# A change to a kernel

A Trainium2 kernel in raw Bass. Each change is traced through the code before it is run; then its result is given, and at the end why.

## The inputs

From the reference program:

~~~python
D_MODEL = 2048
BATCH = 1
SEQ = 256
DEPTH = 2
N_MIXERS = 4
WIDTH = D_MODEL
EPS = 1e-6
CONV_WIDTH = 31
HG_HEAD_DIM = 128
HG_HEADS = WIDTH // HG_HEAD_DIM
HG_CHUNK = 64
DA_HEAD_DIM = 128
DA_HEADS = WIDTH // (2 * DA_HEAD_DIM)
DA_V_DIM = 2 * DA_HEAD_DIM
ROPE_THETA = 500000.0
ROPE_DIM = DA_HEAD_DIM // 4
Q_BLOCK = 128
FN_GROUPS = 8
FN_GROUP_DIM = WIDTH // FN_GROUPS
N_CONV = len(range(0, DEPTH, N_MIXERS))
N_HGRN = len(range(1, DEPTH, N_MIXERS))
N_DIFF = len(range(2, DEPTH, N_MIXERS))
N_FNET = len(range(3, DEPTH, N_MIXERS))
DEPTH_2 = 1
NUM_MIXERS = 2
ATT_HEAD_DIM = 64
ATT_Q_HEADS = D_MODEL // ATT_HEAD_DIM
ATT_KV_HEADS = ATT_Q_HEADS // 8
ATT_GROUP = ATT_Q_HEADS // ATT_KV_HEADS
WINDOW = 128
ATT_BLOCK = WINDOW
ROPE_THETA_2 = 10000.0
QKV_WIDTH = (ATT_Q_HEADS + 2 * ATT_KV_HEADS) * ATT_HEAD_DIM
SSM_D_INNER = 2 * D_MODEL
SSM_HEAD_DIM = 64
SSM_HEADS = SSM_D_INNER // SSM_HEAD_DIM
SSM_GROUPS = 8
SSM_HEADS_PER_GROUP = SSM_HEADS // SSM_GROUPS
def setup_inputs(seed=0):
    out = dict(first_inputs(seed))
    for name, value in second_inputs(seed + 1).items():
        if name != "x":
            out[name + "_2"] = value
    return out
def setup_inputs(seed=0):
    import zlib
    import numpy as np
    out = dict(_drawn_inputs(seed))
    spreads = {}
    factors = {'conv_norm': 3.629,
     'conv_dw_b': 2.884,
     'conv_ln_g': 4.503,
     'conv_ln_b': 5.29,
     'hgrn_o_norm': 5.939,
     'mixer_norm_2': 8.0,
     'ffn_norm_2': 6.002,
     'attn_q_norm_2': 8.0,
     'attn_k_norm_2': 8.0,
     'attn_sinks_2': 41.104}
    for name, (base, spread) in spreads.items():
        noise = np.random.default_rng([zlib.crc32(name.encode()), seed]).standard_normal(out[name].shape)
        drawn = base * np.exp(spread * noise) if base else spread * noise
        out[name] = jnp.asarray(drawn.astype(out[name].dtype))
    for name, factor in factors.items():
        out[name] = (out[name] * factor).astype(out[name].dtype)
    return out
~~~

## The kernel

This version passes the check below. Parts that the changes do not touch are left out, as marked.

~~~python
from contextlib import ExitStack
import numpy as np
import concourse.bass as bass
from concourse import mybir
F32 = mybir.dt.float32
F32R = mybir.dt.float32r
I32 = mybir.dt.int32
ACT = mybir.ActivationFunctionType
ALU = mybir.AluOpType
AX = mybir.AxisListType
P = 128
D = 2048
S = 256
TB = S // P
KT = D // P
GC = 512
CK = 2
CPG = KT // CK
SLOTS = 4
EPS = 1e-6
TAPS = 31
PAD = TAPS // 2
VP = S + 2 * PAD + 2
HPG = GC // P
HD = 64
QH = D // HD
KVH = QH // 8
D_FF = 5632
FKT = D_FF // P
FJ = D_FF // GC
FCH = FKT // CK
LEVELS = [64, 32, 16, 8, 4, 2, 1]
TWO_PI = 2 * np.pi
LN_MIN = 2.0 ** -64
(R_DWB, R_LNG, R_LNB, R_NORM0, R_NORM1, R_NORM2, R_NORM3, R_F0, R_F1, R_B0, R_B1) = range(TAPS, TAPS + 11)
ROWS = TAPS + 11
class Phase:
    def __init__(self, iters, per_iter, chunk0, pair0, uses0, chunks=CPG, lead=0):
        self.chunk0, self.pair0, self.uses0 = chunk0, pair0, uses0
        assert iters == 1 or per_iter % 2 == 0
        self.uses_per = [sum(self.pair(k) == p for k in range(per_iter)) for p in range(2)]
        head = [(k, c) for cs in (range(chunks - 4), (chunks - 4, chunks - 3), (chunks - 2, chunks - 1))
                for k in range(lead) for c in cs]
        self.seq = head + [(k, c) for k in range(lead, per_iter) for c in range(chunks)]
        self.last = {k: i for i, (k, c) in enumerate(self.seq) if c == chunks - 1}
        self.chunks = chunks
        self.chunk1 = chunk0 + iters * len(self.seq)
        self.uses1 = [uses0[p] + iters * self.uses_per[p] for p in range(2)]
    def pair(self, k):
        return (self.pair0 + k) % 2
    def base(self, j):
        return self.chunk0 + j * len(self.seq)
    def done(self, j, k):
        return self.base(j) + self.last[k] + 1
    def use(self, j, k):
        return self.uses0[self.pair(k)] + j * self.uses_per[self.pair(k)] + k // 2
    def end(self, k):
        return self.last[k] + 1
def phases():
    out, chunk, pair, uses = {}, 0, 0, [0, 0]
    for name, iters, per, more in (
            ("conv_ab", 4, 2, {}), ("conv_z", 1, 4, {}), ("conv_out", 1, 4, {}), ("hgrn", 4, 4, {}),
            ("hgrn_z", 1, 4, {}), ("hgrn_out", 1, 4, {}), ("kv_q", 1, 5, {}), ("att_out", 1, 4, {"lead": 2}),
            ("gate_up", FJ, 2, {}), ("down", 1, 4, {"chunks": FCH})):
        out[name] = Phase(iters, per, chunk, pair, uses, **more)
        pair = out[name].pair(iters * per)
        chunk, uses = out[name].chunk1, out[name].uses1
    return out
def is_first(j):
    return isinstance(j, int) and j == 0
class Hooks(dict):
    def put(self, tick, step):
        self.setdefault(tick, []).append(step)
        return self
    def later(self, ticks):
        return Hooks({t - ticks: steps for t, steps in self.items() if t >= ticks})
    def with_(self, other):
        for t, steps in other.items():
            self.setdefault(t, []).extend(steps)
        return self
def build(nc, t, out):
    ph = phases()
    ctx = ExitStack()
    with ctx:
        def sb(stack, name, shape, dt=F32):
            return stack.enter_context(nc.sbuf_tensor(name, shape, dt))
        def sem(name):
            return ctx.enter_context(nc.semaphore(name))
# ... lines 89 to 91 left out
        x = sb(ctx, "x", [P, TB, D])
        h_hi = sb(ctx, "h_hi", [P, KT, S], F32R)
        h_lo = sb(ctx, "h_lo", [P, KT, S], F32R)
        fg = sb(ctx, "fg", [P, TB, GC])
        ident = sb(ctx, "ident", [P, P])
        feat = sb(ctx, "feat", [P, KT, ROWS])
        eps = sb(ctx, "eps", [P, 1])
        ssq = sb(ctx, "ssq", [P, TB, 4])
        rms = sb(ctx, "rms", [P, 2, TB])
        rs = sb(ctx, "rs", [P, 4, TB])
        none = sb(ctx, "none", [P, 2])
        mix = ExitStack()
        y_hi = sb(mix, "y_hi", [P, KT, S], F32R)
        ones = sb(mix, "ones", [P, P])
        lmask = sb(mix, "lmask", [P, len(LEVELS), P], I32)
        wmask = sb(mix, "wmask", [P, 3 * P])
        inv_freq = sb(mix, "inv_freq", [P, HD // 2])
        onorm = sb(mix, "onorm", [P, P])
        qkn = sb(mix, "qkn", [P, 2, HD])
        sinks = sb(mix, "sinks", [P, QH])
        posi = sb(mix, "posi", [P, TB], I32)
        lbt = sb(mix, "lbt", [P, 2, 2, KT])
        cs = sb(mix, "cs", [P, 2, TB, HD // 2])
        conv_s = ExitStack()
        y_lo = sb(conv_s, "y_lo", [P, KT, S], F32R)
        vpad = sb(conv_s, "vpad", [P, KT, VP])
        cy = sb(conv_s, "cy", [P, KT, S])
        szt = sb(conv_s, "szt", [P, KT, S])
        atok = sb(conv_s, "atok", [P, TB, GC])
        sg = sb(conv_s, "sg", [P, TB, GC])
        rows = cy[0:ROWS, 0:8, :].rearrange("p a b -> p (a b)")
        ln_std = sb(conv_s, "ln_std", [P, S])
        ln_rstd = sb(conv_s, "ln_rstd", [P, S])
        conv_s.close()
        hs = ExitStack()
        o_all = sb(hs, "o_all", [P, 4, TB, GC])
        qtok = sb(hs, "qtok", [P, TB, GC])
        aftok = sb(hs, "aftok", [P, TB, GC])
        abtok = sb(hs, "abtok", [P, TB, GC])
        vtok = sb(hs, "vtok", [P, TB, GC])
        sz = sb(hs, "sz", [P, TB, GC])
        qT = sb(hs, "qT", [P, HPG, S])
        kf = sb(hs, "kf", [P, HPG, S])
        kb = sb(hs, "kb", [P, HPG, S])
        Bc = sb(hs, "Bc", [P, HPG, S])
        Xc = sb(hs, "Xc", [P, HPG, S])
        E = sb(hs, "E", [P, 2, 2, HPG, S])
        ST = sb(hs, "ST", [P, 2, HPG, 2, P])
        ssh = sb(hs, "ssh", [P, 3, 2 * HPG])
        hs.close()
        yl2 = ExitStack()
        hy_lo = sb(yl2, "hy_lo", [P, KT, S], F32R)
        apad = sb(yl2, "apad", [P, 5, TB, GC])
# ... lines 145 to 153 left out
        PT = sb(yl2, "PT", [P, 2, 3 * P])
        rot = sb(yl2, "rot", [P, 2, 4, TB, HD // 2])
        ang = sb(yl2, "ang", [P, 3, TB, HD // 2])
        posf = sb(yl2, "posf", [P, TB])
        ast = sb(yl2, "ast", [P, 9, 16])
        yl2.close()
        mix.close()
        f_hi = sb(ctx, "f_hi", [P, FKT, S], F32R)
        f_lo = sb(ctx, "f_lo", [P, FKT, S], F32R)
        acc = ctx.enter_context(nc.psum_tensor("acc", [P, 2, TB, GC], F32))
        T = ctx.enter_context(nc.psum_tensor("T", [P, 4, 512], F32))
        T01 = T[:, 0:2, :]
        T23 = T[:, 2:4, :]
        raw_in = [sem(f"raw_in{s}") for s in range(SLOTS)]
        hi_ready, split_ready, chunk_used = sem("hi_ready"), sem("split_ready"), sem("chunk_used")
        pair_free = [sem("pair_free0"), sem("pair_free1")]
        small_in, table_in, x_in = sem("small_in"), sem("table_in"), [sem(f"x_in{k}") for k in range(4)]
        const_ready, feat_T, feat_ready = sem("const_ready"), sem("feat_T"), sem("feat_ready")
        lb_diff, lb_ready = sem("lb_diff"), sem("lb_ready")
        x_done = sem("x_done")
        n_sq, n_ms, n_std, n_rstd, n_T, n_hi, n_lo = (sem(f"norm_{s}") for s in ("sq", "ms", "std", "rstd", "T", "hi", "lo"))
        c_a, c_sg, c_v, c_T, c_pad, c_tap = (sem(f"conv_{s}") for s in ("a", "sg", "v", "T", "pad", "tap"))
        c_z, c_zT, c_zc, c_mean, c_d, c_sq, c_var, c_std, c_n, c_act, c_g, c_hi, c_lo = (
            sem(f"ln_{s}") for s in ("z", "zT", "zc", "mean", "d", "sq", "var", "std", "n", "act", "g", "hi", "lo"))
        g_raw, g_T, g_act, g_aff, g_D, g_E, g_G, g_mm, g_S = (
            sem(f"hgrn_{s}") for s in ("raw", "T", "act", "aff", "D", "E", "G", "mm", "S"))
        g_av, g_o, g_ss, g_std, g_on, g_z, g_y, g_yT, g_hi, g_lo = (
            sem(f"hgrn_{s}") for s in ("av", "o", "ss", "std", "on", "z", "y", "yT", "yhi", "ylo"))
        a_cs, a_ang, a_ev, a_sq, a_ss, a_std, a_rp, a_T, a_cp = (
            sem(f"att_{s}") for s in ("cs", "ang", "ev", "sq", "ss", "std", "rope", "T", "cp"))
        a_s, a_sm, a_m, a_p, a_sink, a_pt, a_ptc, a_o, a_y, a_yT, a_hi, a_lo = (
            sem(f"att_{s}") for s in ("s", "sm", "m", "p", "sink", "pt", "ptc", "o", "y", "yT", "yhi", "ylo"))
        f_g, f_y, f_T, f_h, f_l = (sem(f"ffn_{s}") for s in ("g", "y", "T", "hi", "lo"))
        out_ready, out_done = sem("out_ready"), sem("out_done")
        def rounded(ap):
            return ap.bitcast(F32)
        def flat(ap):
            return ap.rearrange("p a b -> p (a b)")
        def group_columns(k):
            return slice(k * GC, (k + 1) * GC)
        def slots(base, i):
            return base + i, i % SLOTS, base * (16 // SLOTS) + 16 * (i // SLOTS + 1)
        block = ctx.enter_context(nc.Block())
        @block.sync
        def _(sp):
# ... lines 199 to 201 left out
            def stream(name, j, source):
                base = ph[name].base(j)
                for i, (k, c) in enumerate(ph[name].seq):
                    n, slot, _ = slots(base, i)
                    W, col = source(k)
                    if not (isinstance(n, int) and n < SLOTS):
                        sp.wait_ge(split_ready, n - SLOTS + 1)
                    sp.dma_start(raw[:, slot, :, :], W[c * CK * P:(c + 1) * CK * P, bass.ds(col, GC)]
                                 .rearrange("(k p) n -> p k n", p=P)).then_inc(raw_in[slot], 16)
            W = t["conv_w_in"][0]
            ab = lambda j: stream("conv_ab", j, lambda k: (W, k * D + j * GC))
            ab(0)
            with sp.Fori(1, 4) as j:
                ab(j)
            stream("conv_z", 0, lambda k: (W, 2 * D + k * GC))
            stream("conv_out", 0, lambda k: (t["conv_w_out"][0], k * GC))
# ... lines 218 to 232 left out
        def _(pool):
            nc.gpsimd.memset(eps[:, :], EPS).then_inc(const_ready, 1)
            nc.gpsimd.memset(ones[:, :], 1.0 / D).then_inc(const_ready, 1)
            nc.gpsimd.memset(vpad[:, :, :], 0.0).then_inc(const_ready, 1)
        @block.tensor
        def _(pe):
            def transposes(dst, src, done):
                for q in range(4):
                    for tb in range(TB):
                        at = (q % 2) * S + tb * P
                        last = nc.tensor.transpose(dst[:, q // 2, at:at + P], src[:, tb, q * P:(q + 1) * P], ident[:, :])
                last.then_inc(done, 1)
            def stream(name, j, hi, lo, hooks=None, need=None):
                p = ph[name]
                base = p.base(j)
                for i, (k, c) in enumerate(p.seq):
                    n, slot, _ = slots(base, i)
                    if need is not None and k == 0:
                        need(c)
                    if c == 0 and not (isinstance(p.use(j, k), int) and p.use(j, k) == 0):
                        pe.wait_ge(pair_free[p.pair(k)], 2 * p.use(j, k))
                    pe.wait_ge(split_ready, n + 1)
                    for kk in range(CK):
                        for tb in range(TB):
                            kt = c * CK + kk
                            o, a = acc[:, p.pair(k), tb, :], slice(tb * P, (tb + 1) * P)
                            nc.tensor.matmul(o, hi[:, kt, a], w_hi[:, slot, kk, :], start=kt == 0, stop=False)
                            nc.tensor.matmul(o, hi[:, kt, a], w_lo[:, slot, kk, :], start=False, stop=False)
                            last = nc.tensor.matmul(o, lo[:, kt, a], w_hi[:, slot, kk, :], start=False,
                                                    stop=kt == p.chunks * CK - 1)
                    last.then_inc(chunk_used, 1)
                    for f in (hooks or {}).get(i, ()):
                        f()
            def x_turn(s, k, free=None):
                if s == 0:
                    pe.wait_ge(x_in[k], 16)
                else:
                    pe.wait_ge(x_done, 4 * (s - 1) + k + 1)
                if k and s:
                    pe.wait_ge(n_lo, 4 * s + k)
                elif k > 1:
                    pe.wait_ge(n_lo, k - 1)
                if free is not None:
                    pe.wait_ge(*free)
                transposes(T23 if s == 0 and k % 2 else T01, x[:, :, group_columns(k)], n_T)
            def x_turns(name, s, free):
                at = Hooks()
                for k in range(4):
                    at.put(ph[name].end(k) + (4 if ph[name].last[k] == ph[name].last.get(0, 0) + 2 else 2),
                           lambda k=k: x_turn(s, k, free if k == 0 else None))
                return at
            def normed(s):
                return lambda c: pe.wait_ge(n_lo, 4 * s + c // 2 + 1)
            pe.wait_ge(small_in, 16 * 11)
            for kt in range(KT):
                last = nc.tensor.transpose(T[:, 2 + kt // 8, (kt % 8) * ROWS:(kt % 8 + 1) * ROWS],
                                           rows[:, kt * P:(kt + 1) * P], ident[0:ROWS, 0:ROWS])
            last.then_inc(feat_T, 1)
            x_turn(0, 0)
            pe.wait_ge(feat_ready, 2)
            x_turn(0, 1)
            def v_turn(j):
                pe.wait_ge(c_v, j + 1)
                if not is_first(j):
                    pe.wait_ge(c_pad, 2 * j)
                transposes(T01, atok, c_T)
            def ab(j):
                if is_first(j):
                    stream("conv_ab", j, h_hi, h_lo, Hooks().put(0, lambda: x_turn(0, 2)).put(1, lambda: x_turn(0, 3)), normed(0))
                else:
                    stream("conv_ab", j, h_hi, h_lo, Hooks().put(4, lambda: v_turn(j - 1)))
            ab(0)
            with pe.Fori(1, 4) as j:
                ab(j)
            def z_turn(k):
                pe.wait_ge(c_z, k + 1)
                if k == 0:
                    pe.wait_ge(c_pad, 8)
                else:
                    pe.wait_ge(c_zc, 2 * k)
                transposes(T01, sg, c_zT)
            def mean(j):
                pe.wait_ge(c_tap, 4 * TAPS * (j + 1))
                for kt in range(4 * j, 4 * j + 4):
                    last = nc.tensor.matmul(T[:, 2, 0:S], ones[:, :], cy[:, kt, :], start=kt == 0, stop=kt == KT - 1)
                if j == 3:
                    last.then_inc(c_mean, 1)
            def variance():
                for q in range(4):
                    pe.wait_ge(c_sq, q + 1)
                    for i in range(4):
                        last = nc.tensor.matmul(T[:, 3, 0:S], ones[:, :],
                                                (atok, sg)[q % 2].rearrange("p a (b c) -> p (a b) c", c=S)[:, i, :],
                                                start=q == 0 and i == 0, stop=q == 3 and i == 3)
                    last.then_inc(c_var, 1)
            at = Hooks().put(4, lambda: v_turn(3)).put(9, lambda: mean(0)).put(10, lambda: mean(1)).put(11, lambda: mean(2))
            for k in range(3):
                at.put(8 * k + 12, lambda k=k: z_turn(k))
            stream("conv_z", 0, h_hi, h_lo, at)
            z_turn(3)
            mean(3)
            variance()
            stream("conv_out", 0, y_hi, y_lo, x_turns("conv_out", 1, (c_zc, 8)), lambda c: pe.wait_ge(c_lo, c // 2 + 1))
            def turn(j, i, src):
                pe.wait_ge(g_raw, 4 * j + i + 1)
                if i == 2:
                    pe.wait_ge(g_act, 5 * j + 1)
                elif i == 0 and not is_first(j):
                    pe.wait_ge(g_o, 2 * j)
                transposes(T23 if i == 1 else T01, src, g_T)
            def level(j, l):
                pe.wait_ge(g_G, 9 * j + l + 1)
                if l:
                    pe.wait_ge(g_S, 9 * j + l)
                e = E[:, l % 2, :, :, :]
                for h in range(HPG):
                    for b in range(2):
# ... lines 350 to 352 left out
                        q = qT[:, h, tl] if l == 1 else e[:, 1, h, tl]
                        last = nc.tensor.matmul(o, e[:, 0, h, sl], q, start=True, stop=True)
                last.then_inc(g_mm, 1)
            def av(j):
                pe.wait_ge(g_S, 9 * j + 9)
                for h in range(HPG):
                    v = lambda s: vtok[:, s, h * P:(h + 1) * P]
                    for tb in range(TB):
                        o = T[:, tb, h * P:(h + 1) * P]
                        nc.tensor.matmul(o, ST[:, 1, h, tb, :], v(tb), start=True, stop=False)
                        last = nc.tensor.matmul(o, ST[:, 0, h, 1 - tb, :], v(1 - tb), start=False, stop=True)
                last.then_inc(g_av, 1)
            def process(j):
                at = Hooks().put(0, lambda: turn(j, 0, qtok)).put(1, lambda: turn(j, 1, aftok)).put(3, lambda: turn(j, 2, abtok))
                for l in range(9):
                    at.put(10 + 2 * l, lambda l=l: level(j, l))
                return at.put(28, lambda: av(j))
            def qaai(j):
                if is_first(j):
                    stream("hgrn", j, h_hi, h_lo, x_turns("conv_out", 1, None).later(32), normed(1))
                else:
                    stream("hgrn", j, h_hi, h_lo, process(j - 1))
# ... lines 375 to 377 left out
            def gated_turn(k):
                pe.wait_ge(g_y, k + 1)
                if k:
                    pe.wait_ge(g_lo, 2 * k)
                transposes(T23, sz, g_yT)
# ... lines 383 to 388 left out
            def k_turn():
                pe.wait_ge(a_rp, 1)
                for h in range(KVH):
                    for tb in range(TB):
                        last = nc.tensor.transpose(T[:, h // 2, (h % 2) * S + tb * P:(h % 2) * S + tb * P + P],
                                                   kdup[:, tb, h, :, :].rearrange("p a b -> p (a b)"), ident[:, :])
                last.then_inc(a_T, 1)
            def q_turn(g):
                pe.wait_ge(a_rp, g + 2)
                pe.wait_ge(a_cp, 2)
                if g:
                    pe.wait_ge(a_ptc, 8 * g)
                transposes(T01, ar, a_T)
# ... lines 402 to 412 left out
            def turn_p(g, i):
                for h in (2 * i, 2 * i + 1):
# ... lines 415 to 419 left out
                    for b in range(3):
                        last = nc.tensor.transpose(T[:, h % 2, b * P:(b + 1) * P], sm[:, h, b * P:(b + 1) * P], ident[:, :])
                    last.then_inc(a_pt, 1)
            def mix_v(g, i):
                for h in (2 * i, 2 * i + 1):
                    pe.wait_ge(a_ptc, 8 * g + h + 1)
                    v = lambda tb: kvtok[:, tb, S + g * HD:S + (g + 1) * HD]
                    o = lambda tb: T[:, 2 + tb, h * HD:(h + 1) * HD]
                    nc.tensor.matmul(o(0), PT[:, h % 2, 0:P], v(0), start=True, stop=True)
                    nc.tensor.matmul(o(1), PT[:, h % 2, P:2 * P], v(0), start=True, stop=False)
                    nc.tensor.matmul(o(1), PT[:, h % 2, 2 * P:3 * P], v(1), start=False, stop=True).then_inc(a_o, 1)
            def y_turn(g):
                pe.wait_ge(a_y, g + 1)
                transposes(T23, ay, a_yT)
# ... lines 434 to 447 left out
            def f_turn(j):
                pe.wait_ge(f_y, j + 1)
                if not is_first(j):
                    pe.wait_ge(f_l, 2 * j)
                transposes(T01, fg, f_T)
            def gu(j):
                if is_first(j):
                    stream("gate_up", j, h_hi, h_lo, x_turns("att_out", 3, None).later(32), normed(3))
                else:
                    stream("gate_up", j, h_hi, h_lo, Hooks().put(3, lambda: f_turn(j - 1)))
# ... lines 458 to 463 left out
        def _(act):
            A = nc.scalar.activation
# ... lines 466 to 481 left out
            def stream(name, j, hooks=None):
                base = ph[name].base(j)
                for i in range(len(ph[name].seq)):
                    n, slot, loads = slots(base, i)
                    act.wait_ge(raw_in[slot], loads)
                    if not (isinstance(n, int) and n < SLOTS):
                        act.wait_ge(chunk_used, n - SLOTS + 1)
                    A(w_hi[:, slot, :, :], raw[:, slot, :, :], ACT.Copy).then_inc(hi_ready, 1)
                    for f in (hooks or {}).get(i, ()):
                        f()
            def evacuate(name, j, k, norm, dst, func=ACT.Copy, done=None):
                act.wait_ge(n_rstd, norm + 1)
                act.wait_ge(chunk_used, ph[name].done(j, k))
                for tb in range(TB):
                    A(dst[:, tb, :], acc[:, ph[name].pair(k), tb, :], func, scale=rs[:, norm, tb:tb + 1]).then_inc(pair_free[ph[name].pair(k)], 1)
                nc.scalar.drain().then_inc(done, 1)
            def x_hi(s, k):
                act.wait_ge(n_T, 4 * s + k + 1)
                bank = 2 * (k % 2) if s == 0 else 0
                for q in range(4):
                    kt = 4 * k + q
                    last = A(h_hi[:, kt, :], T[:, bank + q // 2, (q % 2) * S:(q % 2 + 1) * S], ACT.Copy,
                             scale=feat[:, kt, R_NORM0 + s:R_NORM0 + s + 1])
                last.then_inc(n_hi, 1)
            def x_squares(s, k):
                if s == 0:
                    act.wait_ge(x_in[k], 16)
                else:
                    act.wait_ge(x_done, 4 * (s - 1) + k + 1)
                nc.scalar.drain()
                for tb in range(TB):
                    last = A(fg[:, tb, :], x[:, tb, group_columns(k)], ACT.Square, accum_out=ssq[:, tb, k:k + 1])
                last.then_inc(n_sq, 1)
            def x_std(s):
                if s == 0:
                    act.wait_ge(const_ready, 3)
                act.wait_ge(n_ms, s + 1)
                A(rms[:, 1, :], rms[:, 0, :], ACT.Sqrt, scale=1.0 / D, bias=eps[:, 0:1]).then_inc(n_std, 1)
            def x_norm(name, s):
                at = Hooks()
                for k in range(4):
                    e = ph[name].end(k)
                    at.put(e + 3, lambda k=k: x_squares(s, k)).put(e + 4, lambda k=k: x_hi(s, k))
                return at.put(ph[name].end(3) + 5, lambda: x_std(s))
            act.wait_ge(feat_T, 1)
            for b in range(2):
                A(feat[:, 8 * b:8 * b + 8, :].rearrange("p a b -> p (a b)"), T[:, 2 + b, 0:8 * ROWS], ACT.Copy).then_inc(feat_ready, 1)
            act.wait_ge(feat_ready, 2)
            def bounds_out():
                act.wait_ge(lb_diff, 2)
                for d in range(2):
                    A(lbt[:, d, 1, :], lbt[:, d, 0, :], ACT.Sigmoid, scale=-1.0)
                    A(lbt[:, d, 0, :], lbt[:, d, 0, :], ACT.Sigmoid).then_inc(lb_ready, 1)
            def pad_copy(j):
                act.wait_ge(c_T, j + 1)
                for b in range(2):
                    A(vpad[:, bass.ds(4 * j + 2 * b, 2), PAD:PAD + S], T[:, b, :].rearrange("p (a b) -> p a b", a=2),
                      ACT.Copy).then_inc(c_pad, 1)
            def a_out(j):
                if not is_first(j):
                    act.wait_ge(c_T, j)
                evacuate("conv_ab", j, 0, 0, atok, ACT.Copy, c_a)
            def b_out(j):
                evacuate("conv_ab", j, 1, 0, sg, ACT.Sigmoid, c_sg)
            def ab(j):
                at = Hooks()
                if is_first(j):
                    for k in range(4):
                        at.put(k, lambda k=k: x_hi(0, k)).put(4 + k // 2, lambda k=k: x_squares(0, k))
                    at.put(6, lambda: x_std(0)).put(7, tables).put(12, bounds_out)
                else:
                    at.put(2, lambda: b_out(j - 1)).put(6, lambda: pad_copy(j - 1))
                stream("conv_ab", j, at.put(10, lambda: a_out(j)))
            ab(0)
            with act.Fori(1, 4) as j:
                ab(j)
            def z_out(k):
                if k:
                    act.wait_ge(c_zT, k)
                evacuate("conv_z", 0, k, 0, sg, ACT.Silu, c_z)
            def z_copy(k):
                act.wait_ge(c_zT, k + 1)
                for b in range(2):
                    A(szt[:, 4 * k + 2 * b:4 * k + 2 * b + 2, :].rearrange("p a b -> p (a b)"), T[:, b, :],
                      ACT.Copy).then_inc(c_zc, 1)
            at = Hooks().put(2, lambda: b_out(3)).put(6, lambda: pad_copy(3))
            for k in range(3):
                at.put(8 * k + 10, lambda k=k: z_out(k)).put(8 * k + 15, lambda k=k: z_copy(k))
            stream("conv_z", 0, at)
            def layer_norm():
                z_out(3)
                z_copy(3)
                for q in range(4):
                    act.wait_ge(c_d, q + 1)
                    if q >= 2:
                        act.wait_ge(c_var, q - 1)
                    A(flat((atok, sg)[q % 2]), flat(cy[:, 4 * q:4 * q + 4, :]), ACT.Square).then_inc(c_sq, 1)
                act.wait_ge(c_var, 4)
                A(ln_std[:, :], T[:, 3, 0:S], ACT.Sqrt, bias=eps[:, 0:1]).then_inc(c_std, 1)
                for q in range(2):
                    ln_act(q)
                ln_hi(0)
            def ln_act(q):
                act.wait_ge(c_n, q + 1)
                for kt in range(4 * q, 4 * q + 4):
                    last = A(cy[:, kt, :], cy[:, kt, :], ACT.Silu, scale=feat[:, kt, R_LNG:R_LNG + 1], bias=feat[:, kt, R_LNB:R_LNB + 1])
                last.then_inc(c_act, 1)
            def ln_hi(q):
                act.wait_ge(c_g, q + 1)
                A(y_hi[:, 4 * q:4 * q + 4, :], cy[:, 4 * q:4 * q + 4, :], ACT.Copy).then_inc(c_hi, 1)
            at = Hooks().put(3, layer_norm).put(4, lambda: ln_hi(1)).put(4, lambda: ln_act(2)).put(5, lambda: ln_hi(2))
            at.put(5, lambda: ln_act(3)).put(6, lambda: ln_hi(3))
            stream("conv_out", 0, at.with_(x_norm("conv_out", 1)))
            def raw_out(j, k, dst):
                if not is_first(j):
                    if k < 3:
                        act.wait_ge(g_T, 3 * (j - 1) + k + 1)
                    else:
                        act.wait_ge(g_av, j)
                evacuate("hgrn", j, k, 1, dst, ACT.Copy, g_raw)
            def q_copy(j):
                act.wait_ge(g_T, 3 * j + 1)
                if not is_first(j):
                    act.wait_ge(g_mm, 9 * j)
                A(flat(qT[:, :, :]), flat(T01), ACT.Copy).then_inc(g_act, 1)
            def gates(j, d):
                act.wait_ge(g_T, 3 * j + 2 + d)
                if not is_first(j):
                    act.wait_ge(g_on, j)
                s = Bc[:, :, :] if d == 0 else E[:, 1, 0, :, :]
                a = (T23, T01)[d]
                A(flat(s), flat(a), ACT.Sigmoid)
                A(flat((kf, kb)[d][:, :, :]), flat(a), ACT.Sigmoid, scale=-1.0).then_inc(g_act, 1)
            def ln(j, d):
                act.wait_ge(g_aff, 2 * j + d + 1)
                s = Bc[:, :, :] if d == 0 else E[:, 1, 0, :, :]
                A(flat(s), flat(s), ACT.Ln).then_inc(g_act, 1)
            def exp(j, l):
                act.wait_ge(g_D, 8 * j + max(l, 1))
                e = E[:, l % 2, :, :, :].rearrange("p a b c -> p (a b c)")
                A(e, e, ACT.Exp).then_inc(g_E, 1)
            def take(j, l):
                act.wait_ge(g_mm, 9 * j + l + 1)
                if l == 0 and not is_first(j):
                    act.wait_ge(g_av, j)
                A(ST[:, l, :, :, :].rearrange("p a b c -> p (a b c)"), flat(T01), ACT.Copy).then_inc(g_S, 1)
            def o_out(j):
                act.wait_ge(g_av, j + 1)
                A(flat(E[:, 1, 0, :, :]), flat(T01), ACT.Copy).then_inc(g_o, 1)
                A(flat(E[:, 1, 1, :, :]), flat(T01), ACT.Square).then_inc(g_o, 1)
            def o_std(j):
                act.wait_ge(g_ss, j + 1)
                A(ssh[:, 1, :], ssh[:, 0, :], ACT.Sqrt, scale=1.0 / P, bias=eps[:, 0:1]).then_inc(g_std, 1)
            def process(j):
                at = Hooks().put(3, lambda: q_copy(j)).put(4, lambda: gates(j, 0)).put(6, lambda: gates(j, 1))
                at.put(6, lambda: ln(j, 0)).put(8, lambda: ln(j, 1)).put(10, lambda: exp(j, 0))
                for l in range(2):
                    at.put(13 + 2 * l, lambda l=l: take(j, l))
                for l in range(2, 9):
                    at.put(11 + 2 * l, lambda l=l: exp(j, l))
                return at.put(30, lambda: o_out(j)).put(31, lambda: o_std(j))
            def qaai(j):
                at = x_norm("conv_out", 1).later(32) if is_first(j) else Hooks().put(0, lambda: raw_out(j - 1, 3, vtok)).with_(process(j - 1))
                for k, dst in enumerate((qtok, aftok, abtok)):
                    at.put(8 * k + 10, lambda k=k, dst=dst: raw_out(j, k, dst))
                stream("hgrn", j, at)
# ... lines 648 to 650 left out
            def hz_out(k):
                if k:
                    act.wait_ge(g_yT, k)
                evacuate("hgrn_z", 0, k, 1, sz, ACT.Silu, g_z)
            def hz_hi(k):
                act.wait_ge(g_yT, k + 1)
                for b in range(2):
                    A(flat(y_hi[:, 4 * k + 2 * b:4 * k + 2 * b + 2, :]), T[:, 2 + b, :], ACT.Copy).then_inc(g_hi, 1)
            at = Hooks().put(0, lambda: raw_out(3, 3, vtok)).with_(process(3))
            for k in range(4):
                at.put(8 * k + 10, lambda k=k: hz_out(k)).put(8 * k + 13, lambda k=k: hz_hi(k))
            stream("hgrn_z", 0, at)
            def sines():
                act.wait_ge(a_ang, 1)
                A(cs[:, 0, :, :].rearrange("p a b -> p (a b)"), ang[:, 0, :, :].rearrange("p a b -> p (a b)"), ACT.Sin)
                A(cs[:, 1, :, :].rearrange("p a b -> p (a b)"), ang[:, 1, :, :].rearrange("p a b -> p (a b)"), ACT.Sin).then_inc(a_cs, 1)
            stream("hgrn_out", 0, at.later(32).with_(x_norm("hgrn_out", 2)).put(16, sines))
            def q_out(g):
                if g >= 0:
                    act.wait_ge(a_rp, g + 1)
                src = kvtok if g < 0 else aq
                evacuate("kv_q", 0, g + 1, 2, src, ACT.Copy, a_ev)
                w = KVH * HD if g < 0 else GC
                A(asq[:, :, 0:w], src[:, :, 0:w], ACT.Square).then_inc(a_sq, 1)
            def q_std(g):
                act.wait_ge(a_ss, g + 2)
                w = 2 * KVH if g < 0 else 16
                A(ast[:, 1, 0:w], ast[:, 0, 0:w], ACT.Sqrt, scale=1.0 / HD, bias=eps[:, 0:1]).then_inc(a_std, 1)
            def qk_copy(g):
                act.wait_ge(a_T, g + 2)
                dst = kT if g < 0 else aqT
                for b in range(2):
                    A(flat(dst[:, 2 * b:2 * b + 2, :]), T[:, b, :], ACT.Copy).then_inc(a_cp, 1)
            def exps(g, h0, h1):
                act.wait_ge(a_m, g + 1)
# ... lines 686 to 692 left out
            def p_copy(g, i):
                for h in (2 * i, 2 * i + 1):
                    act.wait_ge(a_pt, 8 * g + h + 1)
                    if 8 * g + h >= 2:
                        act.wait_ge(a_o, 8 * g + h - 1)
                    A(PT[:, h % 2, :], T[:, h % 2, 0:3 * P], ACT.Copy).then_inc(a_ptc, 1)
            def y_out_hi(g):
                act.wait_ge(a_yT, g + 1)
                for b in range(2):
                    A(flat(y_hi[:, 4 * g + 2 * b:4 * g + 2 * b + 2, :]), T[:, 2 + b, :], ACT.Copy).then_inc(a_hi, 1)
            at = Hooks()
            for g in range(-1, 4):
# ... lines 705 to 721 left out
            def g_out(j):
                if not is_first(j):
                    act.wait_ge(f_T, j)
                evacuate("gate_up", j, 0, 3, fg, ACT.Silu, f_g)
            def f_hi_out(j):
                act.wait_ge(f_T, j + 1)
                for b in range(2):
                    A(f_hi[:, bass.ds(4 * j + 2 * b, 2), :], T[:, b, :].rearrange("p (a b) -> p a b", a=2),
                      ACT.Copy).then_inc(f_h, 1)
            def gu(j):
                at = x_norm("att_out", 3).later(32) if is_first(j) else Hooks().put(5, lambda: f_hi_out(j - 1))
                stream("gate_up", j, at.put(10, lambda: g_out(j)))
# ... lines 734 to 738 left out
        def _(dve):
            V = nc.vector
            TT = nc.vector.tensor_tensor
            STT = nc.vector.scalar_tensor_tensor
            def settle():
                return nc.vector.drain()
            def stream(name, j, hooks=None):
                base = ph[name].base(j)
                for i in range(len(ph[name].seq)):
                    n, slot, _ = slots(base, i)
                    dve.wait_ge(hi_ready, n + 1)
                    TT(w_lo[:, slot, :, :], raw[:, slot, :, :], rounded(w_hi[:, slot, :, :]), ALU.subtract).then_inc(split_ready, 1)
                    for f in (hooks or {}).get(i, ()):
                        f()
            def low(dst, src, hi, done):
                TT(dst, src, rounded(hi), ALU.subtract).then_inc(done, 1)
            def x_lo(s, k):
                dve.wait_ge(n_hi, 4 * s + k + 1)
                bank = 2 * (k % 2) if s == 0 else 0
                for q in range(4):
                    kt = 4 * k + q
                    last = STT(out=h_lo[:, kt, :], in0=T[:, bank + q // 2, (q % 2) * S:(q % 2 + 1) * S],
                               scalar=feat[:, kt, R_NORM0 + s:R_NORM0 + s + 1], in1=rounded(h_hi[:, kt, :]),
                               op0=ALU.mult, op1=ALU.subtract)
                last.then_inc(n_lo, 1)
            def residual(name, k):
                dve.wait_ge(chunk_used, ph[name].done(0, k))
                for tb in range(TB):
                    TT(x[:, tb, group_columns(k)], acc[:, ph[name].pair(k), tb, :], x[:, tb, group_columns(k)],
                       ALU.add).then_inc(pair_free[ph[name].pair(k)], 1)
                settle().then_inc(out_ready if name == "down" else x_done, 1)
            def x_sums(s):
                dve.wait_ge(n_sq, 4 * (s + 1))
                V.tensor_reduce(rms[:, 0, :], ssq[:, :, :], AX.X, ALU.add).then_inc(n_ms, 1)
            def x_rstd(s):
                dve.wait_ge(n_std, s + 1)
                V.reciprocal(rs[:, s, :], rms[:, 1, :]).then_inc(n_rstd, 1)
            def x_norm(name, s):
                at = Hooks()
                for k in range(4):
                    e = ph[name].end(k)
                    at.put(e + 2, lambda k=k: residual(name, k)).put(e + 5, lambda k=k: x_lo(s, k))
                return at.put(ph[name].end(3) + 4, lambda: x_sums(s)).put(ph[name].end(3) + 6, lambda: x_rstd(s))
            def v_out(j):
                dve.wait_ge(c_a, j + 1)
                dve.wait_ge(c_sg, j + 1)
                TT(atok[:, :, :], atok[:, :, :], sg[:, :, :], ALU.mult).then_inc(c_v, 1)
            def taps(j, part, parts):
                n = 4 * TAPS
                for i in range(part * n // parts, (part + 1) * n // parts):
                    tap, q = i // 4, i % 4
                    kt = bass.ds(4 * j + q, 1)
                    y, v = flat(cy[:, kt, :]), flat(vpad[:, kt, tap:tap + S])
                    w = flat(feat[:, kt, tap:tap + 1])
                    if tap == 0:
                        if i == 0:
                            dve.wait_ge(c_pad, 2 * (j + 1))
                        V.tensor_scalar(y, v, w, flat(feat[:, kt, R_DWB:R_DWB + 1]), ALU.mult, ALU.add).then_inc(c_tap, 1)
                    else:
                        dve.wait_ge(c_tap, j * n + i - 3)
                        STT(out=y, in0=v, scalar=w, in1=y, op0=ALU.mult, op1=ALU.add).then_inc(c_tap, 1)
            def bounds_in():
                for d, (r0, r1) in enumerate(((R_F0, R_F1), (R_B0, R_B1))):
                    TT(lbt[:, d, 0, :], feat[:, :, r1], feat[:, :, r0], ALU.subtract).then_inc(lb_diff, 1)
            def ab(j, oldest):
                at = Hooks()
                if is_first(j):
                    for k in range(4):
                        at.put(k, lambda k=k: x_lo(0, k))
                    at.put(5, lambda: x_sums(0)).put(6, lambda: x_rstd(0)).put(8, bounds_in)
                else:
                    at.put(3, lambda: v_out(j - 1))
                    for c in range(8):
                        if not oldest:
                            at.put(c, lambda c=c: taps(j - 2, 8 + c, 16))
                        at.put(8 + c, lambda c=c: taps(j - 1, c, 16))
                stream("conv_ab", j, at)
            dve.wait_ge(feat_ready, 2)
            ab(0, False)
            ab(1, True)
            with dve.Fori(2, 4) as j:
                ab(j, False)
            at = Hooks().put(3, lambda: v_out(3))
            for c in range(8):
                at.put(c, lambda c=c: taps(2, 8 + c, 16))
# ... lines 824 to 826 left out
            def block_of(q):
                return cy[:, 4 * q:4 * q + 4, :]
            def layer_norm():
                settle()
# ... lines 831 to 842 left out
            def ln_gate(q):
                dve.wait_ge(c_zc, 8)
                dve.wait_ge(c_act, q + 1)
                TT(block_of(q), block_of(q), szt[:, 4 * q:4 * q + 4, :], ALU.mult).then_inc(c_g, 1)
            def ln_lo(q):
                dve.wait_ge(c_hi, q + 1)
                low(y_lo[:, 4 * q:4 * q + 4, :], block_of(q), y_hi[:, 4 * q:4 * q + 4, :], c_lo)
# ... lines 850 to 866 left out
            def scans(j):
                dve.wait_ge(g_act, 5 * j + 5)
                lf = E[:, 1, 0, :, :]
                for h in range(HPG):
                    V.tensor_tensor_scan(Bc[:, h, :], Bc[:, h, :], Bc[:, h, :], 0.0, ALU.add, ALU.bypass)
                    V.tensor_tensor_scan(Xc[:, h, 1:S], lf[:, h, 0:S - 1], lf[:, h, 0:S - 1], 0.0, ALU.add, ALU.bypass)
                V.memset(Xc[:, :, 0:1], 0.0)
                settle()
            def halves(a, c):
                v = a.rearrange("p h (b two c) -> p (h b) two c", two=2, c=c)
                return v[:, :, 0, :], v[:, :, 1, :]
            def bounds(c):
                n = HPG * S // (2 * c)
                f = halves(Bc[:, :, :], c)[0][:, :, c - 1:c]
                b = halves(Xc[:, :, :], c)[1][:, :, 0:1]
                return f.to_broadcast([P, n, c]), b.to_broadcast([P, n, c])
            def width(l):
                return P if l == 0 else LEVELS[l - 2]
# ... lines 885 to 912 left out
            def take(j, l):
                settle()
                dve.wait_ge(g_mm, 9 * j + l + 1)
                ps = flat(T01)
                V.memset(none[:, :], 0.0)
                V.copy_predicated(ST[:, 1, :, :, :].rearrange("p a b c -> p (a b) c"),
                                  lmask[:, l - 2, :].unsqueeze(1).to_broadcast([P, 8, P]),
                                  ps.rearrange("p (a c) -> p a c", c=P)).then_inc(g_S, 1)
            def o_norm(j):
                dve.wait_ge(g_o, 2 * (j + 1))
                V.tensor_reduce(ssh[:, 0, :], E[:, 1, 1, :, :].rearrange("p a (b c) -> p (a b) c", c=P), AX.X, ALU.add).then_inc(g_ss, 1)
            def o_scale(j):
                dve.wait_ge(g_std, j + 1)
# ... lines 926 to 942 left out
            def qaai(j):
                stream("hgrn", j, x_norm("conv_out", 1).later(32) if is_first(j) else process(j - 1))
# ... lines 945 to 947 left out
            def gate(k):
                dve.wait_ge(g_on, k + 1)
                dve.wait_ge(g_z, k + 1)
                TT(sz[:, :, :], sz[:, :, :], o_all[:, k, :, :], ALU.mult).then_inc(g_y, 1)
            def z_lo(k):
                for b in range(2):
                    dve.wait_ge(g_hi, 2 * k + b + 1)
                    kk = slice(4 * k + 2 * b, 4 * k + 2 * b + 2)
                    low(flat(hy_lo[:, kk, :]), T[:, 2 + b, :], flat(y_hi[:, kk, :]), g_lo)
# ... lines 957 to 990 left out
            def rotations():
                dve.wait_ge(a_cs, 1)
                H2 = HD // 2
                for w in range(2):
                    for i, (f, half) in enumerate(((0, 0), (0, 1), (1, 1), (1, 0))):
                        TT(rot[:, w, i, :, :], cs[:, f, :, :],
                           qkn[:, w, half * H2:(half + 1) * H2].unsqueeze(1).to_broadcast([P, TB, H2]), ALU.mult)
                settle()
            stream("hgrn_out", 0, at.later(32).with_(x_norm("hgrn_out", 2)).put(15, angles).put(18, rotations))
            def sums(g):
                dve.wait_ge(a_sq, g + 2)
                nh = KVH if g < 0 else 8
                V.tensor_reduce(ast[:, 0, 0:TB * nh].rearrange("p (a b) -> p a b", a=TB),
                                asq[:, :, 0:nh * HD].rearrange("p a (b c) -> p a b c", c=HD), AX.X, ALU.add).then_inc(a_ss, 1)
            def rope(g):
                dve.wait_ge(a_std, g + 2)
# ... lines 1007 to 1032 left out
            def masked(g, half):
                for h in range(4 * half, 4 * half + 4):
                    dve.wait_ge(a_s, 8 * g + h + 1)
                    if g and h == 0:
                        dve.wait_ge(a_pt, 8 * g)
                    STT(out=sm[:, h, :], in0=T[:, h % 4, 0:3 * P], scalar=HD ** -0.5, in1=wmask[:, :],
                        op0=ALU.mult, op1=ALU.add).then_inc(a_sm, 1)
            def maxima(g):
                if g:
# ... lines 1042 to 1064 left out
            def y_low(g):
                for b in range(2):
                    dve.wait_ge(a_hi, 2 * g + b + 1)
                    kk = slice(4 * g + 2 * b, 4 * g + 2 * b + 2)
                    low(flat(hy_lo[:, kk, :]), T[:, 2 + b, :], flat(y_hi[:, kk, :]), a_lo)
# ... lines 1070 to 1080 left out
            def u_out(j):
                dve.wait_ge(f_g, j + 1)
                dve.wait_ge(chunk_used, ph["gate_up"].done(j, 1))
                for tb in range(TB):
                    STT(out=fg[:, tb, :], in0=acc[:, ph["gate_up"].pair(1), tb, :], scalar=rs[:, 3, tb:tb + 1], in1=fg[:, tb, :],
                        op0=ALU.mult, op1=ALU.mult).then_inc(pair_free[ph["gate_up"].pair(1)], 1)
                settle().then_inc(f_y, 1)
            def f_lo_out(j):
                for b in range(2):
                    dve.wait_ge(f_h, 2 * j + b + 1)
                    kk = bass.ds(4 * j + 2 * b, 2)
                    low(f_lo[:, kk, :], T[:, b, :].rearrange("p (a b) -> p a b", a=2), f_hi[:, kk, :], f_l)
            def gu(j):
                stream("gate_up", j, x_norm("att_out", 3).later(32) if is_first(j) else
                       Hooks().put(2, lambda: u_out(j - 1)).put(6, lambda: f_lo_out(j - 1)))
# ... lines 1096 to 1112 left out
_INS = ["x", "conv_norm", "conv_w_in", "conv_dw", "conv_dw_b", "conv_ln_g", "conv_ln_b", "conv_w_out", "hgrn_norm",
# ... lines 1114 to 1116 left out
def kernel(**inputs):
# ... lines 1118 to 1122 left out
    for name, a in given.items():
        arrays[f"in_{name}_dram"] = a
        handles[name] = nc.dram_tensor(f"in_{name}_dram", a.shape, mybir.dt.from_np(a.dtype), kind="ExternalInput").ap()
    out = nc.dram_tensor("out_0_dram", (1, S, D), F32, kind="ExternalOutput").ap()
# ... lines 1127 to 1130 left out
~~~

## The check

Each version is built for the chip and then run in the instruction-level simulator with its race detector on. The run must end, and the outputs must be finite and agree with the reference within bounds. A version can fail by a data race, a semaphore race, a deadlock, NaN or inf, wrong values, a read of memory that it has not written, or a refusal by the build. The simulator fills memory that was never written with NaN and refuses most reads of bytes that still belong to an earlier tile.

## Change 1, to the kernel above

~~~diff
--- before.py
+++ after.py
@@ -19,6 +19,10 @@
 SLOTS = 4
 EPS = 1e-6
 TAPS = 31
+PE_TAPS = 10
+DVE_TAPS = TAPS - PE_TAPS
+STEPS = DVE_TAPS + 1
+ADD_STEP = 14
 PAD = TAPS // 2
 VP = S + 2 * PAD + 2
 HPG = GC // P
@@ -113,6 +117,9 @@
         lbt = sb(mix, "lbt", [P, 2, 2, KT])
         cs = sb(mix, "cs", [P, 2, TB, HD // 2])
         conv_s = ExitStack()
+        taps_s = ExitStack()
+        diag = sb(taps_s, "diag", [P, 2, PE_TAPS, P])
+        taps_s.close()
         y_lo = sb(conv_s, "y_lo", [P, KT, S], F32R)
         vpad = sb(conv_s, "vpad", [P, KT, VP])
         cy = sb(conv_s, "cy", [P, KT, S])
@@ -173,6 +180,7 @@
         x_done = sem("x_done")
         n_sq, n_ms, n_std, n_rstd, n_T, n_hi, n_lo = (sem(f"norm_{s}") for s in ("sq", "ms", "std", "rstd", "T", "hi", "lo"))
         c_a, c_sg, c_v, c_T, c_pad, c_tap = (sem(f"conv_{s}") for s in ("a", "sg", "v", "T", "pad", "tap"))
+        c_diag, c_sums = sem("conv_diag"), sem("conv_sums")
         c_z, c_zT, c_zc, c_mean, c_d, c_sq, c_var, c_std, c_n, c_act, c_g, c_hi, c_lo = (
             sem(f"ln_{s}") for s in ("z", "zT", "zc", "mean", "d", "sq", "var", "std", "n", "act", "g", "hi", "lo"))
         g_raw, g_T, g_act, g_aff, g_D, g_E, g_G, g_mm, g_S = (
@@ -296,13 +304,31 @@
                 if not is_first(j):
                     pe.wait_ge(c_pad, 2 * j)
                 transposes(T01, atok, c_T)
+            def tap_sum(j, q):
+                if q == 0:
+                    pe.wait_ge(c_pad, 2 * (j + 1))
+                    if not is_first(j):
+                        pe.wait_ge(c_tap, 4 * STEPS * (j - 1) + 4 * (ADD_STEP + 1))
+                pe.wait_ge(c_diag, 4 * j + q + 1)
+                o = T[:, 2 + q // 2, (q % 2) * S:(q % 2 + 1) * S]
+                for i in range(PE_TAPS):
+                    tap = DVE_TAPS + i
+                    last = nc.tensor.matmul(o, diag[:, q % 2, i, :], flat(vpad[:, bass.ds(4 * j + q, 1), tap:tap + S]),
+                                            start=i == 0, stop=i == PE_TAPS - 1)
+                last.then_inc(c_sums, 1)
+            def tap_sums(j):
+                at = Hooks()
+                for q in range(4):
+                    at.put(8 + 2 * q, lambda q=q: tap_sum(j, q))
+                return at
             def ab(j):
                 if is_first(j):
                     stream("conv_ab", j, h_hi, h_lo, Hooks().put(0, lambda: x_turn(0, 2)).put(1, lambda: x_turn(0, 3)), normed(0))
                 else:
-                    stream("conv_ab", j, h_hi, h_lo, Hooks().put(4, lambda: v_turn(j - 1)))
+                    stream("conv_ab", j, h_hi, h_lo, tap_sums(j - 1).put(4, lambda: v_turn(j - 1)))
             ab(0)
-            with pe.Fori(1, 4) as j:
+            ab(1)
+            with pe.Fori(2, 4) as j:
                 ab(j)
             def z_turn(k):
                 pe.wait_ge(c_z, k + 1)
@@ -312,7 +338,7 @@
                     pe.wait_ge(c_zc, 2 * k)
                 transposes(T01, sg, c_zT)
             def mean(j):
-                pe.wait_ge(c_tap, 4 * TAPS * (j + 1))
+                pe.wait_ge(c_tap, 4 * STEPS * (j + 1) if j == 3 else 4 * (3 * STEPS + ADD_STEP + 1))
                 for kt in range(4 * j, 4 * j + 4):
                     last = nc.tensor.matmul(T[:, 2, 0:S], ones[:, :], cy[:, kt, :], start=kt == 0, stop=kt == KT - 1)
                 if j == 3:
@@ -325,7 +351,7 @@
                                                 (atok, sg)[q % 2].rearrange("p a (b c) -> p (a b) c", c=S)[:, i, :],
                                                 start=q == 0 and i == 0, stop=q == 3 and i == 3)
                     last.then_inc(c_var, 1)
-            at = Hooks().put(4, lambda: v_turn(3)).put(9, lambda: mean(0)).put(10, lambda: mean(1)).put(11, lambda: mean(2))
+            at = tap_sums(3).put(4, lambda: v_turn(3)).put(25, lambda: mean(0)).put(26, lambda: mean(1)).put(27, lambda: mean(2))
             for k in range(3):
                 at.put(8 * k + 12, lambda k=k: z_turn(k))
             stream("conv_z", 0, h_hi, h_lo, at)
@@ -537,6 +563,18 @@
                 for b in range(2):
                     A(vpad[:, bass.ds(4 * j + 2 * b, 2), PAD:PAD + S], T[:, b, :].rearrange("p (a b) -> p a b", a=2),
                       ACT.Copy).then_inc(c_pad, 1)
+            def diagonals(j, q):
+                if q >= 2 or not is_first(j):
+                    act.wait_ge(c_sums, 4 * j + q - 1)
+                for i in range(PE_TAPS):
+                    last = A(diag[:, q % 2, i, :], ident[:, :], ACT.Copy,
+                             scale=flat(feat[:, bass.ds(4 * j + q, 1), DVE_TAPS + i:DVE_TAPS + i + 1]))
+                last.then_inc(c_diag, 1)
+            def v_steps(j):
+                at = Hooks().put(2, lambda: b_out(j)).put(6, lambda: pad_copy(j))
+                for q, tick in enumerate((4, 7, 10, 12)):
+                    at.put(tick, lambda q=q: diagonals(j, q))
+                return at
             def a_out(j):
                 if not is_first(j):
                     act.wait_ge(c_T, j)
@@ -550,10 +588,11 @@
                         at.put(k, lambda k=k: x_hi(0, k)).put(4 + k // 2, lambda k=k: x_squares(0, k))
                     at.put(6, lambda: x_std(0)).put(7, tables).put(12, bounds_out)
                 else:
-                    at.put(2, lambda: b_out(j - 1)).put(6, lambda: pad_copy(j - 1))
+                    at = v_steps(j - 1)
                 stream("conv_ab", j, at.put(10, lambda: a_out(j)))
             ab(0)
-            with act.Fori(1, 4) as j:
+            ab(1)
+            with act.Fori(2, 4) as j:
                 ab(j)
             def z_out(k):
                 if k:
@@ -564,7 +603,7 @@
                 for b in range(2):
                     A(szt[:, 4 * k + 2 * b:4 * k + 2 * b + 2, :].rearrange("p a b -> p (a b)"), T[:, b, :],
                       ACT.Copy).then_inc(c_zc, 1)
-            at = Hooks().put(2, lambda: b_out(3)).put(6, lambda: pad_copy(3))
+            at = v_steps(3)
             for k in range(3):
                 at.put(8 * k + 10, lambda k=k: z_out(k)).put(8 * k + 15, lambda k=k: z_copy(k))
             stream("conv_z", 0, at)
@@ -784,18 +823,25 @@
                 dve.wait_ge(c_sg, j + 1)
                 TT(atok[:, :, :], atok[:, :, :], sg[:, :, :], ALU.mult).then_inc(c_v, 1)
             def taps(j, part, parts):
-                n = 4 * TAPS
+                n = 4 * STEPS
                 for i in range(part * n // parts, (part + 1) * n // parts):
-                    tap, q = i // 4, i % 4
+                    step, q = i // 4, i % 4
                     kt = bass.ds(4 * j + q, 1)
-                    y, v = flat(cy[:, kt, :]), flat(vpad[:, kt, tap:tap + S])
+                    y = flat(cy[:, kt, :])
+                    if i == 0:
+                        dve.wait_ge(c_pad, 2 * (j + 1))
+                    elif step:
+                        dve.wait_ge(c_tap, j * n + i - 3)
+                    if step == ADD_STEP:
+                        dve.wait_ge(c_sums, 4 * j + 2 * (q // 2) + 2)
+                        TT(y, y, T[:, 2 + q // 2, (q % 2) * S:(q % 2 + 1) * S], ALU.add).then_inc(c_tap, 1)
+                        continue
+                    tap = step - (step > ADD_STEP)
+                    v = flat(vpad[:, kt, tap:tap + S])
                     w = flat(feat[:, kt, tap:tap + 1])
-                    if tap == 0:
-                        if i == 0:
-                            dve.wait_ge(c_pad, 2 * (j + 1))
+                    if step == 0:
                         V.tensor_scalar(y, v, w, flat(feat[:, kt, R_DWB:R_DWB + 1]), ALU.mult, ALU.add).then_inc(c_tap, 1)
                     else:
-                        dve.wait_ge(c_tap, j * n + i - 3)
                         STT(out=y, in0=v, scalar=w, in1=y, op0=ALU.mult, op1=ALU.add).then_inc(c_tap, 1)
             def bounds_in():
                 for d, (r0, r1) in enumerate(((R_F0, R_F1), (R_B0, R_B1))):
~~~

### Trace

1. Hunks in order.
 - Constants: `PE_TAPS = 10`, `DVE_TAPS = 21`, `STEPS = 22`, `ADD_STEP = 14`.
 - `diag` [P, 2, 10, P], opened and closed in `taps_s` just before `y_lo`.
 - Semaphores `c_diag`, `c_sums`.
 - PE: `tap_sum` writes T banks 2 and 3 from `diag` and `vpad`; hooks at ticks 8, 10, 12, 14; `ab(1)` leaves the loop.
 - PE: `mean` waits on `c_tap` change; means 0 to 2 move to conv_z ticks 25 to 27.
 - ACT: `diagonals` at ticks 4, 7, 10, 12; `ab(1)` leaves the loop.
 - DVE: `taps` runs 22 steps per channel tile, step 14 adding PSUM.

2. Space and aliasing of `diag`. It takes 2\*10\*128\*4 = 10240 B per partition. `taps_s.close()` precedes `y_lo`, which takes 16\*256\*4 = 16384 B, so `diag` lies inside bytes already budgeted for `y_lo`. Can a `y_lo` write meet a late `diag` read? `ln_lo` writes `y_lo` on DVE after the taps of block 3, whose step 14 waits `c_sums` >= 4\*3+2+2 = 16, the last diagonal matmul. ACT's last `diag` write precedes that through `c_diag`. The tensors of `hs` and `yl2` over the same bytes belong to later phases in the printed lines.

3. Do the operands have values? `diagonals` reads `ident` and `feat`. ACT wrote `feat` itself and waits `feat_ready` 2. `ident` arrives by DMA; ACT's `act.wait_ge(feat_T, 1)` follows PE's `small_in` wait and PE's own use of `ident`. The scale columns are `DVE_TAPS + i` = 21..30, all tap rows (`R_DWB` is 31). `vpad` was zeroed by Pool; ACT waits `const_ready` 3 in `x_std(0)` before any `pad_copy`, and PE waits `c_pad`. The widest window is 30+256 = 286 <= VP = 288.

4. Arithmetic. A matmul is `lhsT.T @ rhs`; a diagonal lhsT gives w[p]\*v[p, n]. PE covers taps 21..30. On DVE, `tap = step - (step > ADD_STEP)` gives 0..13 for steps 0..13 and 14..20 for steps 15..21. All 31 taps appear once, and the bias is in step 0. fp32 operands match fp32 diagonals.

5. Do the groups in one bank destroy each other? q = 0 and q = 1 share bank 2. Per the Trainium skill's PSUM page, a first matmul clears bits over the bank but not data. Group 0 has finished its ten matmuls before group 1 starts, so nothing accumulates afterwards on cleared bits. Bank 3 behaves the same with q = 2, 3. The stream's `acc` is in other banks.

6. Bank collisions. The DVE add at q = 0, 1 waits `c_sums` >= 4j+2, both writers of bank 2; q = 2, 3 wait 4j+4. For the next block, `tap_sum(j, 0)` waits 88(j-1)+60. The adds of a block are i = 56..59, so 60 increments cover all of them: j = 1 waits 60, j = 2 waits 148, j = 3 waits 236. For j = 0, the earlier users of T23 are `x_turn(0, 1)` and `x_turn(0, 3)`; PE in `ab(0)` passed `n_lo` >= 4 through `normed(0)`, after both ACT and DVE reads.

7. Reuse of `diag`. Slot q%2 at global index g = 4j+q needs sum g-2 complete, count g-1, and the wait is `4 * j + q - 1`. Block 0: q = 0, 1 have no wait, q = 2 waits 1, q = 3 waits 2. Block 1, q = 0 waits 3. Each value is exact. `c_sums` rides on the last matmul, and the TensorE page says matmuls start and complete in program order.

8. DVE chain. `i == 0` waits `c_pad`; every later step waits `j*n + i - 3`, which covers the same tile four instructions earlier, the add included. In `ab(j)`, ticks 0..7 run i = 44..87 of block j-2, then ticks 8..15 run i = 0..43 of block j-1, so `c_tap` rises in block order. Part 10 holds i = 55..59, so the add falls at tick 2 of `ab(b+2)`, after the PE sums of `ab(b+1)`.

9. Could this lock up in `ab(j)`? PE tick 8 needs ACT ticks 4 and 6 and DVE tick 2. ACT tick 10 waits PE tick 8; PE there needs chunk 8 only, whose `hi_ready` ACT has already given. ACT tick 12 waits PE tick 10, needing ACT tick 7's diagonal. PE tick 12 needs ACT tick 10, and PE tick 14 needs ACT tick 12. ACT chunk 14 needs `chunk_used` of chunk 10 only. No cycle appears.

10. conv_z. PE tick 12 runs `tap_sum(3, 2)` then `z_turn(0)`, which needs ACT tick 10; ACT `z_copy(0)` waits at tick 15. Means at 25 to 27 wait 4\*(66+15) = 324, covering all adds of block 3 before bank 2 is overwritten, and also blocks 0 to 2 (264). `mean(3)` waits 352 before `variance` touches bank 3. After its tick-25 chunk PE has freed slots through chunk 29, so DVE may reach tick 29. The lines placing `taps(3, ...)` (824 to 826) are left out; spread over ticks 8..23 or 8..31 the add falls near tick 18 or 24, after PE tick 14 and within reach.

11. Legality. The add is VectorE with one PSUM and one SBUF input. ACT writes fp32 SBUF with a [P, 1] scale. PE reads `vpad` at a loop-dependent address, and ACT's scale is likewise loop-dependent; DVE already took such operands, and the Trainium skill does not forbid them on PE or ACT. In the loops j-1 starts at 1, so no wait value is negative, and the peeled `ab(1)` gives `is_first` its integer 0.

12. Weighing. No fault stands on the printed lines. The riskiest access is the rewrite of T banks 2 and 3 by the next block, closed by `pe.wait_ge(c_tap, 4 * STEPS * (j - 1) + 4 * (ADD_STEP + 1))`. Residual doubt rests on dynamic operands on PE and ACT and on the unseen tick placement. The forecast is a pass.

Verdict before the run: it passes the check (chance of passing: 80 in 100).

### Result

The version passed the check.

## Why change 1 passed

A near version failed with a data race:

~~~text
PsumBankConflict: PSUM bank conflict (core 0): DVE READ(T) and the earlier PE WRITE(T) both use PSUM bank 7, partitions 0-31, and nothing orders them: the earlier instruction is PE instruction #468 and engine DVE is only synchronized with PE instructions through #458.
Prior Instruction I-1703 :  PE Matmult out=[dt.float32@T_set+1792:[[2048, 128], [1, 256]]] in=[dt.float32@vpad_set+894:[[4608, 128], [1, 256]], dt.float32@diag_set+2432:[[2560, 128], [1, 128]]] start_tensor_calc=False stop_tensor_calc=True tile_size=(128, 128) tile_position=(0, 0)  update:S[conv_sums]++1
[cut]
~~~

From that version to this one:

~~~diff
--- before.py
+++ after.py
@@ -834,5 +834,5 @@
                         dve.wait_ge(c_tap, j * n + i - 3)
                     if step == ADD_STEP:
-                        dve.wait_ge(c_sums, 4 * j + q + 1)
+                        dve.wait_ge(c_sums, 4 * j + 2 * (q // 2) + 2)
                         TT(y, y, T[:, 2 + q // 2, (q % 2) * S:(q % 2 + 1) * S], ALU.add).then_inc(c_tap, 1)
                         continue
~~~

The change most easily breaks where VectorE reads tap sums out of T while PE still writes the same bank. `o = T[:, 2 + q // 2, ...]` puts q = 0, 1 in one bank and q = 2, 3 in the next. `dve.wait_ge(c_sums, 4 * j + 2 * (q // 2) + 2)` makes each add wait for both sums of its bank: counts 4j+2 and 4j+4.

The near version waited `4 * j + q + 1`, so the q = 2 add waited only 4j+3. The message names PE #468, with `T_set+1792` = 3\*512+256: the last of the ten q = 3 matmuls, in "PSUM bank 7" (acc fills four banks, likely 0 to 3). VectorE was ordered only through #458, ten earlier. Likely that is the last matmul of chunk 14 of `ab(1)`: the add at tick 2 of `ab(2)` follows `hi_ready` 35, which ACT gave after `chunk_used` 31. The same chain already orders q = 0 to 2 there, which likely explains why only the q = 3 sum is named.

The rule, in the PSUM page and the message, goes by bank and quadrant, not address: disjoint columns still collide. The reverse direction, the next block's sums, is held by `4 * STEPS * (j - 1) + 4 * (ADD_STEP + 1)`.

On a chip. No chip run of this version is shown, and a pass in the simulator leaves that open.

The trace in hindsight. The forecast was right. Step 6 decided it: q = 0, 1 wait 4j+2 and q = 2, 3 wait 4j+4, exactly the line that the near version lacked. Step 12 ranked the opposite direction, PE rewriting the banks, as riskiest; that too is closed.

One false step, 6: "the earlier users of T23 are `x_turn(0, 1)` and `x_turn(0, 3)`". The `feat` transposes also wrote banks 2 and 3 of T; `pe.wait_ge(feat_ready, 2)` closes them.

Step 10's placement of `taps(3, ...)` was a guess over left-out lines, and step 3's source of `ident` is not printed. The pass settles, for the simulator, that the unseen placement does not lock up and that loop-dependent operands on PE and ACT are accepted.

To carry over. When several matmul groups share a PSUM bank and another engine reads their results, check that each read waits for every group writing that bank and quadrant that does not itself wait for the read, not only the group whose columns it reads.
